# A change to a kernel

A Trainium2 kernel in Tile. Each change is traced through the code before it is run; then its result is given, and at the end why.

## The inputs

From the reference program:

~~~python
D_MODEL = 1024
BATCH = 1
SEQ = 512
DEPTH = 1
SSD_EXPAND = 2
D_INNER = SSD_EXPAND * D_MODEL
SSD_HEAD_DIM = 64
SSD_HEADS = D_INNER // SSD_HEAD_DIM
SSD_GROUPS = 4
SSD_HEADS_PER_GROUP = SSD_HEADS // SSD_GROUPS
D_STATE = 128
D_CONV = 5
SSD_CHUNK = 128
CONV_DIM = D_INNER + 2 * SSD_GROUPS * D_STATE
NORM_EPS = 1e-5
ATTN_HEAD_DIM = 64
DIL_PATTERNS = ((128, 1), (512, 4), (2048, 16))
N_PATTERNS = len(DIL_PATTERNS)
HEADS_PER_PATTERN = 4
ATTN_HEADS = N_PATTERNS * HEADS_PER_PATTERN
ATTN_WIDTH = ATTN_HEADS * ATTN_HEAD_DIM
ATTN_OUT_WIDTH = HEADS_PER_PATTERN * ATTN_HEAD_DIM
D_FF = 4 * D_MODEL
N_BRANCHES = 2
IN_SPLITS = (D_INNER, CONV_DIM, SSD_HEADS, SSD_HEADS, ATTN_WIDTH, ATTN_WIDTH, ATTN_WIDTH, N_BRANCHES * D_MODEL)
IN_COLS = sum(IN_SPLITS)
kernel_name = "hybrid_ssd_dilated_attn_gated_deepnorm"
_drawn_inputs = setup_inputs
def setup_inputs(seed: int = 0) -> dict:
    key = jax.random.key(seed)
    ks = jax.random.split(key, 24)
    beta = (8.0 * DEPTH) ** -0.25
    nrm = lambda k, shape: jax.random.normal(k, shape, dtype=jnp.float32)
    def dt_bias(k):
        dt = jnp.exp(jax.random.uniform(k, (SSD_HEADS,), minval=math.log(1e-3), maxval=math.log(1e-1)))
        return dt + jnp.log(-jnp.expm1(-dt))
    return {
        "x": nrm(ks[0], (BATCH, SEQ, D_MODEL)),
        "w_in": nrm(ks[1], (D_MODEL, IN_COLS)) * D_MODEL ** -0.5,
        "b_gate": 0.02 * nrm(ks[2], (N_BRANCHES * D_MODEL,)),
        "conv_w": nrm(ks[3], (D_CONV, CONV_DIM)) * D_CONV ** -0.5,
        "conv_b": 0.02 * nrm(ks[4], (CONV_DIM,)),
        "dt_bias_f": dt_bias(ks[5]),
        "dt_bias_b": dt_bias(ks[6]),
        "a_log_f": jnp.log(jax.random.uniform(ks[7], (SSD_HEADS,), minval=1.0, maxval=16.0)),
        "a_log_b": jnp.log(jax.random.uniform(ks[8], (SSD_HEADS,), minval=1.0, maxval=16.0)),
        "d_skip": 1.0 + 0.1 * nrm(ks[9], (SSD_HEADS,)),
        "ssd_norm_w": 1.0 + 0.1 * nrm(ks[10], (D_INNER,)),
        "w_proj_ssd": nrm(ks[11], (D_INNER, D_MODEL)) * D_INNER ** -0.5 * beta,
        "w_proj_attn": nrm(ks[12], (ATTN_OUT_WIDTH, D_MODEL)) * ATTN_OUT_WIDTH ** -0.5 * beta,
        "w_out": nrm(ks[13], (D_MODEL, D_MODEL)) * D_MODEL ** -0.5 * beta,
        "ln1_g": 1.0 + 0.1 * nrm(ks[14], (D_MODEL,)),
        "ln1_b": 0.02 * nrm(ks[15], (D_MODEL,)),
        "w_up": nrm(ks[16], (D_MODEL, D_FF)) * D_MODEL ** -0.5 * beta,
        "w_down": nrm(ks[17], (D_FF, D_MODEL)) * D_FF ** -0.5 * beta,
        "ln2_g": 1.0 + 0.1 * nrm(ks[18], (D_MODEL,)),
        "ln2_b": 0.02 * nrm(ks[19], (D_MODEL,)),
    }
def setup_inputs(seed=0):
    import zlib
    import numpy as np
    out = dict(_drawn_inputs(seed))
    spreads = {}
    factors = {'b_gate': 8.0,
     'conv_b': 8.0,
     'd_skip': 6.31,
     'ssd_norm_w': 3.61,
     'ln1_b': 2.86,
     'ln2_b': 2.859}
    for name, (base, spread) in spreads.items():
        noise = np.random.default_rng([zlib.crc32(name.encode()), seed]).standard_normal(out[name].shape)
        drawn = base * np.exp(spread * noise) if base else spread * noise
        out[name] = __import__('jax').numpy.asarray(drawn.astype(out[name].dtype))
    for name, factor in factors.items():
        out[name] = (out[name] * factor).astype(out[name].dtype)
    return out
~~~

## The kernel

This version passes the check below.

~~~python
import math
from contextlib import ExitStack
import numpy as np
import concourse.bass as bass
import concourse.tile as tile
from concourse import mybir
from concourse._compat import with_exitstack
F32 = mybir.dt.float32
F32R = mybir.dt.float32r
AF = mybir.ActivationFunctionType
ALU = mybir.AluOpType
AX = mybir.AxisListType
P = 128
S = 512
D = 1024
KT = D // P
NCH = S // P
HEADS = 32
GROUPS = 4
HD = 64
EPS = 1e-5
ALPHA = 2.0 ** 0.25
NEG = -1e30
NU, ND = 4, 4
QT = 1.36
CS = 3
WARM = 11
PRIO = 100
TAIL = 4
QT = 1.36
QUOTA = [4, 4, 5, 15]
V_CW, V_CB, V_BG, V_DSK, V_NW = 0, 120, 144, 160, 176
def f32(ap):
    return ap.bitcast(F32)
@with_exitstack
def hybrid_layer_kernel(ctx: ExitStack, tc: tile.TileContext, t: dict, out: bass.AP):
    nc = tc.nc
    act, dve, pool, pe, dma = nc.scalar, nc.vector, nc.gpsimd, nc.tensor, nc.sync
    const = ctx.enter_context(tc.tile_pool(name="const", bufs=1))
    wp = ctx.enter_context(tc.tile_pool(name="wp", bufs=2))
    dram = ctx.enter_context(tc.tile_pool(name="dram", bufs=1, space=bass.MemoryType.DRAM))
    tri = const.tile([P, 6, P], F32, name="tri")
    vec = const.tile([P, 192], F32, name="vec")
    dtv = const.tile([P, P], F32, name="dtv")
    epsv = const.tile([P, 32], F32, name="epsv")
    pool.memset(epsv[:, 0:1], 4.0 * EPS)
    pool.memset(epsv[:, 1:2], EPS)
    ident, t_le, t_ge, t_gt, t_lt, ones = (tri[:, i, :] for i in range(6))
    dr_acr = dram.tile([64, S], F32, name="dr_acr")
    dr_ear = dram.tile([64, S], F32, name="dr_ear")
    dr_qk = dram.tile([12, P, S], F32, name="dr_qk")
    dr_v = dram.tile([S, 768], F32, name="dr_v")
    dr_gate = dram.tile([16, P, S], F32, name="dr_gate")
    dr_st = dram.tile([S, 8], F32, name="dr_st")
    dr_w0 = dram.tile([S, 4], F32, name="dr_w0")
    fillers = [("q", j) for j in range(6)] + [("k", j) for j in range(6)] + [("g", j) for j in range(16)]
    def col_tile(kind, j):
        base = {"z": 0, "x": 16, "B": 32, "C": 36, "q": 40, "k": 46, "g": 52}[kind]
        return t["w_in"][base + j]
    class Stream:
        def __init__(self):
            self.srcs, self.raw, self.hl, self.n = [], {}, {}, 0
        def add(self, ap, width=1024, hold=None):
            self.srcs.append((ap, width, hold))
        def load(self, i):
            if i < len(self.srcs) and i not in self.raw:
                ap, width, hold = self.srcs[i]
                r = wp.tile([P, 1024], F32, name=f"wraw{i}", tag="wraw", bufs=3)
                dma.dma_start(r[:, :width], ap)
                self.raw[i] = r
        def prep(self, i):
            if i < len(self.srcs) and i not in self.hl:
                self.load(i)
                ap, width, hold = self.srcs[i]
                if hold and hold[0] not in held:
                    return
                r = self.raw[i]
                if hold:
                    h = held[hold[0]].tile([P, 1024], F32R, name=f"wh{i}", tag=f"h{hold[1]}", bufs=1)
                    l = held[hold[0]].tile([P, 1024], F32R, name=f"wl{i}", tag=f"l{hold[1]}", bufs=1)
                else:
                    h = wp.tile([P, 1024], F32R, name=f"wh{i}", tag="wh", bufs=2)
                    l = wp.tile([P, 1024], F32R, name=f"wl{i}", tag="wl", bufs=2)
                with tc.high_priority(PRIO):
                    act.copy(h[:, :width], r[:, :width])
                    dve.tensor_sub(l[:, :width], r[:, :width], f32(h[:, :width]))
                self.hl[i] = (h, l)
        def get(self, ahead=1):
            i = self.n
            self.n += 1
            self.prep(i)
            for j in range(i, i + 4):
                self.load(j)
            for j in range(i + 1, i + 1 + ahead):
                self.prep(j)
            return self.hl.pop(i)
    held = {}
    ws = Stream()
    def mm3(ps, ls, rs, first=True, last=True):
        n = len(ls)
        for i, ((lh, ll), (rh, rl)) in enumerate(zip(ls, rs)):
            pe.matmul(ps, lh, rh, start=(first and i == 0), stop=False)
            pe.matmul(ps, lh, rl, start=False, stop=False)
            ins = pe.matmul(ps, ll, rh, start=False, stop=(last and i == n - 1))
        return ins
    edge = ctx.enter_context(tc.tile_pool(name="edge", bufs=1, side="right"))
    edge.tile([P, 56], F32, name="edge")
    yp_ctx = ExitStack()
    yp = yp_ctx.enter_context(tc.tile_pool(name="yp", bufs=1, side="right"))
    ys = [yp.tile([P, S], F32, name=f"y{j}", tag="y", bufs=17) for j in range(16)]
    ps_ctx = ExitStack()
    psp = ps_ctx.enter_context(tc.tile_pool(name="psp", bufs=2, space=bass.MemoryType.PSUM))
    def ps_tile(tag, name, bufs):
        return psp.tile([P, 512], F32, name=name, tag=tag, bufs=bufs)
    pa = ExitStack()
    xp = pa.enter_context(tc.tile_pool(name="xp", bufs=1))
    sp = pa.enter_context(tc.tile_pool(name="sp", bufs=2))
    plan0 = [("B", 0), ("C", 0)] + [("x", j) for j in range(4)]
    mix = []
    nf = 0
    for g in range(GROUPS):
        conv = [] if g == 3 else [("B", g + 1), ("C", g + 1)] + [("x", 4 * g + 4 + j) for j in range(4)]
        light = [] if g else [("z", j) for j in range(4)]
        nz = [] if g == 3 else [("z", 4 * g + 4 + j) for j in range(4)]
        fl = fillers[nf:nf + QUOTA[g]]
        nf += QUOTA[g]
        while nz or fl:
            light += fl[:1] + nz[:1]
            fl, nz = fl[1:], nz[1:]
        seq, na, nb = [], len(light), len(conv)
        while light or conv:
            if light and (not conv or (na - len(light)) * (nb + 1) <= (nb - len(conv) + 1) * (na - 1)):
                seq.append(light.pop(0))
            else:
                seq.append(conv.pop(0))
        mix.append(seq)
    for k in range(KT):
        ws.add(t["w_vd"][k], 832)
    for k, j in plan0 + mix[0] + mix[1] + mix[2] + mix[3]:
        ws.add(col_tile(k, j))
    xh = [xp.tile([P, S], F32R, name=f"xh{k}") for k in range(KT)]
    xl = [xp.tile([P, S], F32R, name=f"xl{k}") for k in range(KT)]
    xs_hl = list(zip(xh, xl))
    warm = sp.tile([P, S], mybir.dt.bfloat16, name="warm", tag="sq", bufs=2)
    dve.memset(warm, 0.0)
    ps_w = ps_tile("tp", "ps_warm", 3)
    for _ in range(WARM):
        pe.matmul(ps_w, warm[:, :P], warm, start=True, stop=True)
    xr = []
    for k in range(KT):
        xr.append(sp.tile([P, S], F32, name=f"xr{k}", tag="x", bufs=8))
        dma.dma_start(xr[k], t["xT"][:, k, :])
        if k < 3:
            ws.load(k)
    dma.dma_start(vec, t["vec"])
    dma.dma_start(dtv, t["dtv"].to_broadcast([P, P]))
    dma.dma_start(tri, t["tri"])
    def split_x(k):
        if k < KT:
            with tc.high_priority(PRIO):
                act.copy(xh[k], xr[k])
                dve.tensor_sub(xl[k], xr[k], f32(xh[k]))
    dve.tensor_scalar(vec[:, V_CW:V_DSK], vec[:, V_CW:V_DSK], 0.5, None, op0=ALU.mult)
    tok = const.tile([P, NCH, P], F32, name="tok")
    acr = const.tile([P, NCH, 64], F32, name="acr")
    wdec = const.tile([P, NCH, 64], F32, name="wdec")
    etot = const.tile([P, NCH, 64], F32, name="etot")
    def v_dt_stage():
        pv = [ps_tile("mm", f"ps_va{i}", 3) for i in range(3)] + [ps_tile("tp", "ps_va3", 3)]
        pd = [ps_tile("tp", f"ps_vb{i}", 3) for i in range(2)] + [ps_tile("y", f"ps_vb{i}", 2) for i in (2, 3)]
        split_x(0)
        ws.prep(0)
        split_x(1)
        for k in range(KT):
            wh, wl = ws.get()
            split_x(k + 2)
            for i in range(NCH):
                xk = [(xh[k][:, i * P:(i + 1) * P], xl[k][:, i * P:(i + 1) * P])]
                mm3(pv[i], xk, [(wh[:, :512], wl[:, :512])], k == 0, k == KT - 1)
                mm3(pd[i][:, :320], xk, [(wh[:, 512:832], wl[:, 512:832])], k == 0, k == KT - 1)
        na = sp.tile([P, 64], F32, name="na", tag="acc", bufs=2)
        act.activation(na, dtv[:, 64:128], AF.Exp)
        dve.tensor_scalar(na, na, -1.0, None, op0=ALU.mult)
        tl = lambda n: sp.tile([P, NCH, 64], F32, name="dt" + n, tag=n, bufs={"G1": 4, "U": 2, "sq": 2}.get(n, 1))
        xb, e, w1, d1 = tl("G1"), tl("G2"), tl("U"), tl("sq")
        for i in range(NCH):
            dve.tensor_add(xb[:, i, :], pd[i][:, 256:320], dtv[:, 0:64])
            vs = sp.tile([P, 2, S], F32, name=f"vs{i}", tag="bc", bufs=2).rearrange("p a s -> p (a s)")
            act.copy(vs[:, 512:768], pd[i][:, 0:256])
            act.copy(vs[:, 0:512], pv[i])
            dma.dma_start(dr_v[i * P:(i + 1) * P, :], vs[:, :768])
        act.activation(e, xb, AF.Abs)
        act.activation(e, e, AF.Exp, scale=-1.0)
        dve.tensor_scalar(w1, e, 1.0, None, op0=ALU.add)
        dve.scalar_tensor_tensor(e, w1, -1.0, e, op0=ALU.add, op1=ALU.subtract)
        act.activation(w1, w1, AF.Ln)
        act.activation(d1, w1, AF.Exp, scale=-1.0)
        dve.tensor_mul(e, e, d1)
        dve.tensor_sub(w1, w1, e)
        dve.scalar_tensor_tensor(tok[:, :, 0:64], xb, 0.0, w1, op0=ALU.max, op1=ALU.add)
        dve.tensor_mul(tok[:, :, 64:128], tok[:, :, 0:64], na.unsqueeze(1).to_broadcast([P, NCH, 64]))
    def cumsum_stage():
        pc = ps_tile("tp", "ps_cum", 3)
        p4 = pc.rearrange("p (a c m) -> p a c m", a=2, c=NCH)
        af, ab = tok[:, :, 64:96], tok[:, :, 96:128]
        pe.matmul(p4[:, 0, :, 0:32], t_le, af, start=True, stop=True)
        pe.matmul(p4[:, 0, :, 32:64], t_ge, ab, start=True, stop=True)
        pe.matmul(p4[:, 1, :, 0:32], t_gt, af, start=True, stop=True)
        pe.matmul(p4[:, 1, :, 32:64], t_lt, ab, start=True, stop=True)
        act.copy(acr, p4[:, 0])
        act.activation(wdec, p4[:, 1], AF.Exp)
        dve.tensor_mul(wdec, wdec, tok[:, :, 0:64])
        pq = ps_tile("tp", "ps_tot", 3)
        pe.matmul(pq[:, :256].rearrange("p (c m) -> p c m", c=NCH), ones, tok[:, :, 64:128], start=True, stop=True)
        act.activation(etot.rearrange("p c m -> p (c m)"), pq[:, :256], AF.Exp)
        pr = ps_tile("tp", "ps_row", 3)
        for c in range(NCH):
            pe.transpose(pr[:64, c * P:(c + 1) * P], acr[:, c, :], ident)
        dve.tensor_scalar(acr[:, :, 32:64], acr[:, :, 32:64], -1.0, None, op0=ALU.mult)
        rows = sp.tile([64, S], F32, name="rows", tag="xw", bufs=1)
        act.copy(rows, pr[:64, :])
        dma.dma_start(dr_acr, rows)
        erows = sp.tile([64, S], F32, name="erows", tag="xwh", bufs=2)
        act.activation(erows, pr[:64, :], AF.Exp)
        dma.dma_start(dr_ear, erows)
    fm = {}
    def conv_silu(ps, ci, dst):
        w = lambda k: vec[:, V_CW + ci * 5 + k:V_CW + ci * 5 + k + 1]
        acc = sp.tile([P, S], F32, name=f"acc{ci}", tag="acc", bufs=2)
        act.activation(acc, ps, AF.Identity, bias=vec[:, V_CB + ci:V_CB + ci + 1], scale=w(2))
        for k, (o0, o1, i0, i1) in ((0, (2, S, 0, S - 2)), (1, (1, S, 0, S - 1)), (3, (0, S - 1, 1, S)), (4, (0, S - 2, 2, S))):
            dve.scalar_tensor_tensor(acc[:, o0:o1], ps[:, i0:i1], w(k), acc[:, o0:o1], op0=ALU.mult, op1=ALU.add)
        act.activation(dst, acc, AF.Tanh)
        dve.scalar_tensor_tensor(dst, dst, 1.0, acc, op0=ALU.add, op1=ALU.mult)
    def tile_task(kind, j):
        wh, wl = ws.get()
        ps = ps_tile("mm", f"ps_{kind}{j}", 3)
        for k in range(0, KT, 2):
            last_mm[0] = mm3(ps, [(wh[:, q * P:(q + 1) * P], wl[:, q * P:(q + 1) * P]) for q in (k, k + 1)], xs_hl[k:k + 2], k == 0, k == KT - 2)
            if k < KT - 2:
                yield QT
        evict(kind, j, ps)
        yield QT
    def evict(kind, j, ps):
        if kind == "x":
            dst = sp.tile([P, S], F32, name=f"x{j}", tag="x", bufs=8)
            conv_silu(ps, j, dst)
            fm["x", j] = dst
        elif kind in "BC":
            dst = sp.tile([P, S], F32, name=f"{kind}{j}", tag=kind, bufs=2)
            conv_silu(ps, (16 if kind == "B" else 20) + j, dst)
            fm[kind, j] = dst
        elif kind == "z":
            th = ys[j]
            act.activation(th, ps, AF.Tanh, scale=0.5)
            dve.scalar_tensor_tensor(th, th, 1.0, ps, op0=ALU.add, op1=ALU.mult)
        elif kind == "g":
            st = xp.tile([P, S], F32, name=f"g{j}", tag="stage", bufs=2)
            act.activation(st, ps, AF.Tanh, scale=0.5, bias=vec[:, V_BG + j:V_BG + j + 1])
            dma.dma_start(dr_gate[j], st)
        else:
            st = xp.tile([P, S], F32, name=f"{kind}{j}", tag="stage", bufs=2)
            sc = 0.125 if kind == "q" else 1.0
            if j < 2:
                act.activation(st, ps, AF.Copy, scale=sc)
            else:
                act.activation(st.rearrange("p (r i) -> p i r", r=4), ps.rearrange("p (i r) -> p i r", r=4), AF.Copy, scale=sc)
            dma.dma_start(dr_qk[{"q": 0, "k": 6}[kind] + j], st)
    last_mm = [None]
    def bg(seq):
        for k, j in seq:
            yield from tile_task(k, j)
    ch = lambda c: slice(c * P, (c + 1) * P)
    h3 = lambda ap: ap.rearrange("p (h d) -> p h d", h=8)
    tail = {}
    def norm(g):
        sq = tail[g]
        ps = ps_tile("tp", f"ps_ms{g}", 3)
        for c in range(NCH):
            pe.matmul(ps[:, c:c + 1], sq[:, ch(c)], ones[:, 0:1], start=True, stop=True)
        rr = sp.tile([P, NCH], F32, name=f"rr{g}", tag="rr", bufs=1)
        act.activation(rr, ps[:, 0:NCH], AF.Sqrt, bias=epsv[:, 0:1], scale=1.0 / 512.0)
        dve.reciprocal(rr, rr)
        yield 6.0
        ps = ps_tile("tp", f"ps_rr{g}", 3)
        for c in range(NCH):
            pe.matmul(ps[:, ch(c)], rr[:, c:c + 1].to_broadcast([P, P]), ident, start=True, stop=True)
        for j in range(4 * g, 4 * g + 4):
            dve.scalar_tensor_tensor(ys[j], ys[j], vec[:, V_NW + j:V_NW + j + 1], ps, op0=ALU.mult, op1=ALU.mult)
    def y_out(g, pr, xt, ms, be, sqs):
        j = 4 * g + pr
        py = ps_tile("y", f"ps_y{j}", 2)
        for c in range(NCH):
            for hh in range(2):
                hs = slice((pr * 2 + hh) * HD, (pr * 2 + hh + 1) * HD)
                pe.matmul(py[hh * HD:(hh + 1) * HD, ch(c)], xt[c][:, hs], ms[hh][:, ch(c)], start=True, stop=True)
        yt = sp.tile([P, S], F32, name=f"yt{j}", tag="acc", bufs=2)
        dve.scalar_tensor_tensor(yt, fm["x", j], vec[:, V_DSK + j:V_DSK + j + 1], py, op0=ALU.mult, op1=ALU.add)
        pool.tensor_add(yt, yt, be[:, 0, :])
        dve.tensor_mul(ys[j], ys[j], yt)
        sq = sp.tile([P, S], F32, name=f"sq{j}", tag="sq", bufs=2)
        act.activation(sq, ys[j], AF.Square)
        if pr:
            pool.tensor_add(sq, sq, sqs[-1])
        sqs.append(sq)
        tail[g] = sq
    late = [None]
    def ssd(g):
        xs = [fm["x", 4 * g + j] for j in range(4)]
        B, C = fm["B", g], fm["C", g]
        ps = ps_tile("tp", f"ps_bt{g}", 3)
        for c in range(NCH):
            pe.transpose(ps[:, ch(c)], B[:, ch(c)], ident)
        bth = sp.tile([P, S], F32R, name=f"bth{g}", tag="bth", bufs=1)
        btl = sp.tile([P, S], F32R, name=f"btl{g}", tag="btl", bufs=1)
        act.copy(bth, ps)
        dve.tensor_sub(btl, ps, f32(bth))
        ps = ps_tile("tp", f"ps_cb{g}", 3)
        for c in range(NCH):
            pe.matmul(ps[:, ch(c)], B[:, ch(c)], C[:, ch(c)], start=True, stop=True)
        cb = []
        for i, m in enumerate((t_le, t_ge)):
            cbm = sp.tile([P, NCH, P], F32, name=f"cb{i}_{g}", tag=f"cb{i}", bufs=1)
            dve.tensor_mul(cbm, ps.rearrange("p (c l) -> p c l", c=NCH), m.unsqueeze(1).to_broadcast([P, NCH, P]))
            cb.append(cbm)
        yield 3.0 if g else 10.0
        if late[0]:
            y_out(*late[0])
        yield 1.5
        xt = []
        for c in range(NCH):
            ps = ps_tile("tp", f"ps_xt{g}_{c}", 3)
            for j in range(4):
                pe.transpose(ps[:, ch(j)], xs[j][:, ch(c)], ident)
            xtok = sp.tile([P, S], F32, name=f"xt{g}_{c}", tag="xt", bufs=4)
            act.copy(xtok, ps)
            xt.append(xtok)
            yield 1.0
        bc = lambda ap: ap.unsqueeze(2).to_broadcast([P, 8, HD])
        prev = {}
        nrm = norm(g - 1) if g else iter(())
        steps = [(i, d, i if d == 0 else 3 - i) for i in range(3) for d in range(2)]
        xws = []
        def weigh(i, d, c):
            hs = slice(d * 32 + g * 8, d * 32 + g * 8 + 8)
            xw = sp.tile([P, S], F32, name=f"xw{g}_{d}_{c}", tag="xw", bufs=1)
            dve.tensor_mul(h3(xw), h3(xt[c]), bc(wdec[:, c, hs]))
            xwh = sp.tile([P, S], F32R, name=f"xwh{g}_{d}_{c}", tag="xwh", bufs=2)
            xwl = sp.tile([P, S], F32R, name=f"xwl{g}_{d}_{c}", tag="xwl", bufs=2)
            ins = act.copy(xwh, xw)
            dve.tensor_sub(xwl, xw, f32(xwh))
            xws.append((xwh, xwl))
            return ins
        weigh(*steps[0])
        for n, (i, d, c) in enumerate(steps):
            hs = slice(d * 32 + g * 8, d * 32 + g * 8 + 8)
            if n < 5:
                ins = weigh(*steps[n + 1])
            yield 3.0
            ps = ps_tile("tp", f"ps_st{g}_{d}_{c}", 3)
            mm3(ps, [(bth[:, ch(c)], btl[:, ch(c)])], [xws[n]])
            nx = c + 1 if d == 0 else c - 1
            pv = sp.tile([P, S], F32, name=f"pv{g}_{d}_{nx}", tag="pv", bufs=6)
            if i == 0:
                act.copy(pv, ps)
            else:
                pool.tensor_mul(h3(pv), h3(prev[d, c]), bc(etot[:, c, hs]))
                dve.tensor_add(pv, pv, ps)
            prev[d, nx] = pv
            if n in (2, 5):
                next(nrm, None)
        yield 2.0
        def head(pr, hh, bcs):
            h = g * 8 + pr * 2 + hh
            U = sp.tile([P, S], F32, name=f"U{h}", tag="U", bufs=2)
            G1 = sp.tile([P, S], F32, name=f"G1_{h}", tag="G1", bufs=4)
            G2 = sp.tile([P, S], F32, name=f"G2_{h}", tag="G2", bufs=1)
            for c in range(NCH):
                act.activation(U[:, ch(c)], bcs[1][:, hh, ch(c)], AF.Identity, bias=acr[:, c, 32 + h:33 + h])
            for c in range(NCH):
                dve.scalar_tensor_tensor(U[:, ch(c)], bcs[0][:, hh, ch(c)], acr[:, c, h:h + 1], U[:, ch(c)], op0=ALU.subtract, op1=ALU.min)
            act.activation(U, U, AF.Exp)
            for c in range(NCH):
                act.activation(G1[:, ch(c)], cb[0][:, c, :], AF.Copy, scale=tok[:, c, h:h + 1])
                act.activation(G2[:, ch(c)], cb[1][:, c, :], AF.Copy, scale=tok[:, c, 32 + h:33 + h])
            dve.tensor_add(G1, G1, G2)
            dve.tensor_mul(G1, G1, U)
            return G1
        sqs = []
        pend = None
        for pr in range(4):
            h0 = g * 8 + pr * 2
            j = 4 * g + pr
            bcs = []
            for d in range(2):
                b2 = sp.tile([P, 2, S], F32, name=f"bc{g}_{pr}_{d}", tag="bc", bufs=2)
                dma.dma_start(b2, dr_acr[d * 32 + h0:d * 32 + h0 + 2, :].rearrange("(o h) s -> o h s", o=1).to_broadcast([P, 2, S]))
                bcs.append(b2)
            be = sp.tile([P, 2, S], F32, name=f"be{g}_{pr}", tag="be", bufs=2)
            for hh in range(2):
                dma.dma_start(be[hh * HD:(hh + 1) * HD], dr_ear.rearrange("(d h) s -> h d s", d=2)[h0 + hh:h0 + hh + 1].to_broadcast([HD, 2, S]))
            po = [ps_tile("tp", f"ps_yo{j}_{d}", 3) for d in range(2)]
            for d in range(2):
                for c in range(1 - d, NCH - d):
                    pe.matmul(po[d][:, ch(c)], prev[d, c][:, pr * P:(pr + 1) * P], C[:, ch(c)], start=True, stop=True)
            dve.tensor_mul(be[:, 0, P:], be[:, 0, P:], po[0][:, P:])
            dve.tensor_mul(be[:, 0, :P], be[:, 1, :P], po[1][:, :P])
            dve.tensor_mul(be[:, 1, P:S - P], be[:, 1, P:S - P], po[1][:, P:S - P])
            pool.tensor_add(be[:, 0, P:S - P], be[:, 0, P:S - P], be[:, 1, P:S - P])
            ms = []
            with tc.issue_after(ins.ins):
                ms.append(head(pr, 0, bcs))
            yield 7.0
            if pend:
                y_out(*pend)
            ms.append(head(pr, 1, bcs))
            yield 7.0
            pend = (g, pr, xt, ms, be, sqs)
        late[0] = pend
    def run(a, b, ta, tb):
        ua = ub = 0.0
        a, b = iter(a), iter(b)
        la = lb = True
        while la or lb:
            if la and (not lb or ua / ta <= ub / tb):
                try:
                    ua += next(a)
                except StopIteration:
                    la = False
            else:
                try:
                    ub += next(b)
                except StopIteration:
                    lb = False
    v_dt_stage()
    for n, _ in enumerate(bg(plan0)):
        if n == 4 * CS + 3:
            with tc.issue_after(last_mm[0].ins):
                cumsum_stage()
    with tc.manual_schedule(engines={mybir.EngineType.PE}):
        for g in range(GROUPS):
            rest = len(mix[g]) - (TAIL if g == 3 else 0)
            run(ssd(g), bg(mix[g][:rest]), 86.5 if g else 93.5, 4 * QT * rest)
        y_out(*late[0])
        for n, (k, j) in enumerate(mix[3][rest:]):
            for _ in tile_task(k, j):
                pass
            if n == 0:
                nrm = norm(3)
            if n in (1, 2):
                next(nrm, None)
    pa.close()
    a_order = [(d, i) for i in range(2) for d in range(3)] + [(d, i) for d in range(3, 8) for i in range(2)]
    for n, (d, i) in enumerate(a_order):
        if n == 12:
            for q in range(2):
                ws.add(t["w_pa"][q], hold=("wb", q))
        ws.add(t["w_ps"][d, i])
    for k in range(4):
        ws.add(t["w_out"][k])
        ws.add(t["w_out"][4 + k], hold=("wo", k))
        ws.add(t["w_up"][k], hold=("wu", k))
    mp = ExitStack()
    mx = mp.enter_context(tc.tile_pool(name="mx", bufs=1, reuse_waits="tile"))
    mixa = [mx.tile([P, S], F32, name=f"mixa{d}", tag="mix", bufs=9) for d in range(8)]
    mixl = []
    ath = [mx.tile([P, S], F32R, name=f"ath{i}") for i in range(2)]
    atl = [mx.tile([P, S], F32R, name=f"atl{i}") for i in range(2)]
    yhp = yp_ctx.enter_context(tc.tile_pool(name="yhp", bufs=1, side="right", reuse_waits="tile"))
    gp = yp_ctx.enter_context(tc.tile_pool(name="gp", bufs=2, side="right", reuse_waits="tile"))
    yh = [yhp.tile([P, S], F32R, name=f"yh{j}") for j in range(16)]
    yl = []
    for j in range(16):
        yl.append(yp.tile([P, S], F32R, name=f"yl{j}", tag="y", bufs=17))
        act.copy(yh[j], ys[j])
        dve.tensor_sub(yl[j], ys[j], f32(yh[j]))
    y_hl = list(zip(yh, yl))
    at_ctx = ExitStack()
    ap = at_ctx.enter_context(tc.tile_pool(name="ap", bufs=1, reuse_waits="tile"))
    def attention():
        vc = ap.tile([P, 4, 512], F32, name="vc")
        acs = [ap.tile([P, S], F32, name=f"ac{i}", tag="vf", bufs=2) for i in range(2)]
        v0 = ap.tile([P, 5, 256], F32, name="v0")
        qk = {}
        def load_qk(n):
            qk[n] = [ap.tile([P, S], F32, name=f"{x}{n}", tag=x, bufs=2) for x in "qk"]
            dma.dma_start(qk[n][0], dr_qk[n])
            dma.dma_start(qk[n][1], dr_qk[6 + n])
        load_qk(0)
        b0 = ap.tile([P, 4, 256], F32, name="b0")
        dma.dma_start(b0, t["bias0"])
        load_qk(1)
        b12 = ap.tile([P, 8, P], F32, name="b12")
        dma.dma_start(b12, t["bias12"])
        st0 = ap.tile([P, NCH, 2, 4], F32, name="st0")
        stc = ap.tile([P, 2, 2, 4, 4], F32, name="stc")
        nm0 = ap.tile([P, NCH, 4], F32, name="nm0")
        nmc = ap.tile([P, 2, 4, 4], F32, name="nmc")
        pt0 = {}
        ptc = {}
        kr = [(max(0, P * b - 64), min(S, P * b + 192)) for b in range(NCH)]
        yield 4.0
        def pair_tiles(n, name):
            tag, bufs = (("tp", 3), ("y", 2))[n]
            return [ps_tile(tag, f"{name}_{hh}", bufs) for hh in range(2)]
        for i in range(2):
            qf, kf = qk[i]
            for bp in range(2):
                pss = pair_tiles(bp, f"ps_s0_{i}{bp}")
                for bb in range(2):
                    b = bp * 2 + bb
                    k0, k1 = kr[b]
                    o = k0 - (P * b - 64)
                    for hh in range(2):
                        pr = slice(hh * HD, (hh + 1) * HD)
                        pe.matmul(pss[hh][:, bb * 256 + o:bb * 256 + o + k1 - k0], qf[pr, b * P:(b + 1) * P], kf[pr, k0:k1], start=True, stop=True)
                for hh in range(2):
                    jj = 2 * i + hh
                    for bb in range(2):
                        b = bp * 2 + bb
                        k0, k1 = kr[b]
                        w, o = k1 - k0, k0 - (P * b - 64)
                        pt = ap.tile([P, 256], F32, name=f"pt0_{jj}{b}")
                        dve.tensor_add(pt[:, :w], pss[hh][:, bb * 256 + o:bb * 256 + o + w], b0[:, jj, o:o + w])
                        dve.reduce_max(st0[:, b, 0, jj:jj + 1], pt[:, :w], axis=AX.X)
                        nm = nm0[:, b, jj:jj + 1]
                        dve.tensor_scalar(nm, st0[:, b, 0, jj:jj + 1], -1.0, None, op0=ALU.mult)
                        act.activation(pt[:, :w], pt[:, :w], AF.Exp, bias=nm, accum_out=st0[:, b, 1, jj:jj + 1])
                        pt0[jj, b] = pt
                yield 3.5
        dma.dma_start(vc, dr_v.rearrange("(i r) d -> i r d", r=4)[:, :, 0:512])
        dma.dma_start(v0[:, 1:4, :], dr_v[64:448, 512:768].rearrange("(c p) d -> p c d", p=P))
        dma.dma_start(v0[0:64, 0, :], dr_v[0:64, 512:768])
        dma.dma_start(v0[0:64, 4, :], dr_v[448:512, 512:768])
        dma.dma_start(dr_st.rearrange("(b p) m -> p b m", p=P), st0.rearrange("p b a j -> p b (a j)"))
        for gg in range(2):
            for i in range(2):
                tl = 2 + gg * 2 + i
                load_qk(tl)
                qf, kf = qk[tl]
                pss = pair_tiles(i, f"ps_s{tl}")
                for r in range(4):
                    rs = slice(r * P, (r + 1) * P)
                    for hh in range(2):
                        pr = slice(hh * HD, (hh + 1) * HD)
                        pe.matmul(pss[hh][:, rs], qf[pr, rs], kf[pr, rs], start=True, stop=True)
                for hh in range(2):
                    jj = i * 2 + hh
                    pt = ap.tile([P, 4, P], F32, name=f"pt{tl}_{hh}")
                    dve.tensor_add(pt, pss[hh].rearrange("p (r k) -> p r k", r=4), b12[:, gg * 4 + jj:gg * 4 + jj + 1, :].to_broadcast([P, 4, P]))
                    ms = stc[:, gg, 0, :, jj]
                    dve.reduce_max(ms, pt, axis=AX.X)
                    nm = nmc[:, gg, jj, :]
                    dve.tensor_scalar(nm, ms, -1.0, None, op0=ALU.mult)
                    for r in range(4):
                        act.activation(pt[:, r, :], pt[:, r, :], AF.Exp, bias=nm[:, r:r + 1], accum_out=stc[:, gg, 1, r, jj:jj + 1])
                    ptc[gg, jj] = pt
                yield 4.0
        s0 = ap.tile([P, 4, 2, 4], F32, name="s0")
        dma.dma_start(s0, dr_st.rearrange("(i r) (a j) -> i r a j", r=4, a=2))
        mxx = ap.tile([P, 4, 4], F32, name="mxx")
        m = [s0[:, :, 0, :], stc[:, 0, 0], stc[:, 1, 0]]
        den = [s0[:, :, 1, :], stc[:, 0, 1], stc[:, 1, 1]]
        dve.tensor_tensor(mxx, m[1], m[2], op=ALU.max)
        dve.tensor_tensor(mxx, mxx, m[0], op=ALU.max)
        wg = ap.tile([P, 3, 4, 4], F32, name="wg")
        td = ap.tile([P, 3, 4, 4], F32, name="td")
        for q in range(3):
            dve.tensor_sub(wg[:, q], m[q], mxx)
        act.activation(wg, wg, AF.Exp)
        for q in range(3):
            dve.tensor_mul(td[:, q], wg[:, q], den[q])
        dve.tensor_add(td[:, 0], td[:, 0], td[:, 1])
        dve.tensor_add(td[:, 0], td[:, 0], td[:, 2])
        dve.reciprocal(td[:, 0], td[:, 0])
        for q in range(3):
            dve.tensor_mul(wg[:, q], wg[:, q], td[:, 0])
        dma.dma_start(dr_w0.rearrange("(i r) j -> i r j", r=4), wg[:, 0])
        w0 = ap.tile([P, NCH, 4], F32, name="w0")
        dma.dma_start(w0, dr_w0.rearrange("(b p) j -> p b j", p=P))
        yield 9.0
        pcl, pn = {}, {}
        nt = [0]
        def tt_tile(name):
            nt[0] += 1
            return ap.tile([P, 4, P], F32, name=name, tag=("q", "k", "tt")[nt[0] % 3], bufs=2)
        def class_t(i, hh, gg):
            jj = 2 * i + hh
            pt = ptc[gg, jj]
            dve.tensor_mul(pt, pt, wg[:, 1 + gg, :, jj].unsqueeze(2).to_broadcast([P, 4, P]))
            ps = ps_tile("tp", f"ps_pt{gg}_{jj}", 3)
            for r in range(4):
                pe.transpose(ps[:, r * P:(r + 1) * P], pt[:, r, :], ident)
            tt = tt_tile(f"tt{gg}_{jj}")
            act.copy(tt.rearrange("p r q -> p (r q)"), ps)
            return tt
        def class_v(i, ptt):
            pcl[i] = ps_tile("y", f"ps_ac{i}", 2)
            for r in range(4):
                for gg in range(2):
                    for hh in range(2):
                        v = vc[:, r, (gg * 2 + i) * P + hh * HD:(gg * 2 + i) * P + (hh + 1) * HD]
                        pe.matmul(pcl[i][hh * HD:(hh + 1) * HD, r * P:(r + 1) * P], v, ptt[hh, gg][:, r, :], start=(gg == 0), stop=(gg == 1))
        cuts = [[(0, 64, 0), (64, 192, 1)], [(0, 128, 1), (128, 256, 2)], [(0, 128, 2), (128, 256, 3)], [(0, 128, 3), (128, 192, 4)]]
        def near_t(i, b):
            w = kr[b][1] - kr[b][0]
            for hh in range(2):
                pt = pt0[2 * i + hh, b]
                dve.tensor_scalar(pt[:, :w], pt[:, :w], w0[:, b, 2 * i + hh:2 * i + hh + 1], None, op0=ALU.mult)
            ps = ps_tile("tp", f"ps_pn{i}_{b}", 3)
            tt = tt_tile(f"tn{i}_{b}")
            for hh in range(2):
                for q, (c0, c1, ck) in enumerate(cuts[b]):
                    pe.transpose(ps[:c1 - c0, (q * 2 + hh) * P:(q * 2 + hh + 1) * P], pt0[2 * i + hh, b][:, c0:c1], ident)
            if all(c1 - c0 == P for c0, c1, _ in cuts[b]):
                act.copy(tt.rearrange("p r q -> p (r q)"), ps)
            else:
                for q, (c0, c1, ck) in enumerate(cuts[b]):
                    act.copy(tt[:c1 - c0, 2 * q:2 * q + 2, :], ps[:c1 - c0, q * 256:(q + 1) * 256].rearrange("p (h q) -> p h q", h=2))
            return tt
        def near_v(i, b, tt):
            if b == 0:
                pn[i] = ps_tile("y", f"ps_an{i}", 2)
            for q, (c0, c1, ck) in enumerate(cuts[b]):
                for hh in range(2):
                    pr = slice(hh * HD, (hh + 1) * HD)
                    n = c1 - c0
                    pe.matmul(pn[i][pr, b * P:(b + 1) * P], v0[:n, ck, (2 * i + hh) * HD:(2 * i + hh + 1) * HD], tt[:n, q * 2 + hh, :], start=(q == 0), stop=(q == 1))
            if b == NCH - 1:
                merge(i)
        def merge(i):
            ac = acs[i]
            act.copy(ac.rearrange("p (i r) -> p i r", r=4), pcl[i].rearrange("p (r i) -> p i r", r=4))
            dve.tensor_add(ac, ac, pn[i])
            act.copy(ath[i], ac)
            dve.tensor_sub(atl[i], ac, f32(ath[i]))
        todo = []
        def later():
            while todo:
                todo.pop(0)()
        for i in range(2):
            tts = {}
            for hh in range(2):
                for gg in range(2):
                    tts[hh, gg] = class_t(i, hh, gg)
                    yield 1.4
            later()
            todo.append(lambda i=i, tts=tts: class_v(i, tts))
            for b in range(NCH):
                tt = near_t(i, b)
                yield 2.4
                later()
                todo.append(lambda i=i, b=b, tt=tt: near_v(i, b, tt))
        later()
    ps_a = {}
    def proj_a(d, i):
        wh, wl = ws.get()
        if i == 0:
            ps_a[d] = ps_tile("mm", f"ps_pa{d}", 3)
        ps = ps_a[d]
        for k in range(0, 8, 2):
            mm3(ps, [(wh[:, q * P:(q + 1) * P], wl[:, q * P:(q + 1) * P]) for q in (k, k + 1)], y_hl[i * 8 + k:i * 8 + k + 2], first=(i == 0 and k == 0), last=(i == 1 and k == 6))
            if k < 6:
                yield QT
        if i == 1:
            ga = gp.tile([P, S], F32, name=f"ga{d}", tag="ga", bufs=3)
            dma.dma_start(ga, dr_gate[d])
            dve.scalar_tensor_tensor(mixa[d], ga, 1.0, ps, op0=ALU.add, op1=ALU.mult)
        yield QT
    def proj_b(d):
        wh, wl = wb[d // 4]
        o = (d % 4) * 2
        gb = gp.tile([P, S], F32, name=f"gb{d}", tag="ga", bufs=3)
        dma.dma_start(gb, dr_gate[8 + d])
        ps = ps_tile("tp", f"ps_pb{d}", 3)
        mm3(ps, [(wh[:, (o + k) * P:(o + k + 1) * P], wl[:, (o + k) * P:(o + k + 1) * P]) for k in range(2)], list(zip(ath, atl)))
        mb = gp.tile([P, S], F32, name=f"mb{d}", tag="ga", bufs=3)
        dve.scalar_tensor_tensor(mb, gb, 1.0, ps, op0=ALU.add, op1=ALU.mult)
        dve.tensor_add(mb, mb, mixa[d])
        mixl.append(mx.tile([P, S], F32R, name=f"mixl{d}", tag="mix", bufs=9))
        act.copy(mixh[d], mb)
        dve.tensor_sub(mixl[d], mb, f32(mixh[d]))
    def proj_bg(order):
        for d, i in order:
            yield from proj_a(d, i)
    with tc.manual_schedule(engines={mybir.EngineType.PE}):
        run(attention(), proj_bg(a_order[:12]), 73.0, 48 * QT)
    at_ctx.close()
    mh = mp.enter_context(tc.tile_pool(name="mh", bufs=1, reuse_waits="tile"))
    mixh = [mh.tile([P, S], F32R, name=f"mixh{d}") for d in range(8)]
    held["wo"] = mp.enter_context(tc.tile_pool(name="wop", bufs=1, reuse_waits="tile"))
    wb_ctx = ExitStack()
    held["wb"] = wb_ctx.enter_context(tc.tile_pool(name="wbp", bufs=1, reuse_waits="tile"))
    wb = [ws.get() for _ in range(2)]
    for d, i, bs in ((6, 0, (0, 1)), (6, 1, (2, 3)), (7, 0, (4, 5)), (7, 1, (6, 7))):
        for _ in proj_a(d, i):
            pass
        for q in bs:
            proj_b(q)
    wb_ctx.close()
    yp_ctx.close()
    ps_ctx.close()
    lp = ctx.enter_context(tc.tile_pool(name="lp", bufs=1, side="right", reuse_waits="tile"))
    h1 = [lp.tile([P, D], F32, name=f"h1_{i}") for i in range(4)]
    hth = lp.tile([P, KT, S], F32R, name="hth")
    htl = lp.tile([P, KT, S], F32R, name="htl")
    lng = []
    def load_ln(i):
        g = lp.tile([P, 2, D], F32, name=f"ln{i}", tag="ln", bufs=1)
        dma.dma_start(g, t["ln"][2 * i:2 * i + 2].rearrange("(o a) d -> o a d", o=1).to_broadcast([P, 2, D]))
        return g
    def layer_norm(r, g, eps, tag):
        st = lp.tile([P, 2, 6], F32, name=f"st{tag}", tag="bst", bufs=2)
        mv = lp.tile([P, 32], F32, name=f"mv{tag}", tag="bmv", bufs=2)
        for i in range(2):
            dve.bn_stats(st[:, i, :], r[:, i * 512:(i + 1) * 512])
        dve.bn_aggr(mv[:, 0:2], st)
        act.activation(mv[:, 1:2], mv[:, 1:2], AF.Sqrt, bias=epsv[:, eps:eps + 1])
        dve.reciprocal(mv[:, 1:2], mv[:, 1:2])
        dve.scalar_tensor_tensor(r, r, mv[:, 0:1], g[:, 0, :], op0=ALU.subtract, op1=ALU.mult)
        dve.scalar_tensor_tensor(r, r, mv[:, 1:2], g[:, 1, :], op0=ALU.mult, op1=ALU.add)
    for f in range(2):
        for i in range(16):
            if f or i >= NU:
                ws.add(t["w_up"][f * 16 + i])
        for c in range(2):
            for i in range(8):
                ws.add(t["w_dn"][f, c, i], hold=("dn", i) if (f, c) == (1, 1) and i >= 8 - ND else None)
    pw = ctx.enter_context(tc.tile_pool(name="pw", bufs=1, space=bass.MemoryType.PSUM, reuse_waits="tile"))
    def bank(n, name):
        return pw.tile([P, 512], F32, name=name, tag=f"b{n}", bufs=1)
    rot = [3, 4, 0, 1, 6, 7, 5, 2]
    nrot = [0]
    def next_bank(name):
        nrot[0] += 1
        return bank(rot[(nrot[0] - 1) % 8], name)
    pso_b = [(6, 7), (5, 2), (3, 4), (0, 1)]
    pso_t = [bank(n, f"ps_o{n}") for n in range(8)]
    pso = [[pso_t[n] for n in b] for b in pso_b]
    def out_mm(i, k, wh, wl):
        ts_ = slice(i * P, (i + 1) * P)
        for c in range(2):
            cs = slice(c * 512, (c + 1) * 512)
            mm3(pso[i][c], [(mixh[k][:, ts_], mixl[k][:, ts_])], [(wh[:, cs], wl[:, cs])], first=(k == 0), last=(k == KT - 1))
    wu_ctx = ExitStack()
    held["wu"] = wu_ctx.enter_context(tc.tile_pool(name="wu", bufs=1, side="right", reuse_waits="tile"))
    wo, wu = [], []
    for k in range(4):
        w = ws.get(3)
        wo.append(ws.get(2))
        wu.append(ws.get(1))
        for i in range(4):
            out_mm(i, k, *w)
        if k == 0:
            g1 = load_ln(0)
        dma.dma_start(h1[k], t["x"][k * P:(k + 1) * P, :])
    def out_tail(i):
        for k in range(4):
            out_mm(i, 4 + k, *wo[k])
        for c in range(2):
            cs = slice(c * 512, (c + 1) * 512)
            dve.scalar_tensor_tensor(h1[i][:, cs], h1[i][:, cs], 2.0 * ALPHA, pso[i][c], op0=ALU.mult, op1=ALU.add)
        layer_norm(h1[i], g1, 0, f"a{i}")
    def h1_transpose(i):
        ts_ = slice(i * P, (i + 1) * P)
        for q in range(2):
            ps = bank(pso_b[i][q], f"ps_ht{i}{q}")
            for k in range(4):
                pe.transpose(ps[:, k * P:(k + 1) * P], h1[i][:, (q * 4 + k) * P:(q * 4 + k + 1) * P], ident)
            hs = hth[:, q * 4:q * 4 + 4, ts_]
            p3 = ps.rearrange("p (k s) -> p k s", k=4)
            act.copy(hs, p3)
            dve.tensor_sub(htl[:, q * 4:q * 4 + 4, ts_], p3, f32(hs))
    ht_hl = [(hth[:, k, :], htl[:, k, :]) for k in range(KT)]
    pre = []
    def up_mm(ps, wh, wl, ts_):
        mm3(ps[:, ts_], [(wh[:, k * P:(k + 1) * P], wl[:, k * P:(k + 1) * P]) for k in range(KT)], [(h[:, ts_], l[:, ts_]) for h, l in ht_hl])
    def up_first(i):
        pre.append(bank((6, 7, 5, 2)[i], f"ps_u0_{i}"))
        up_mm(pre[i], *wu[i], slice(0, 256))
    out_tail(0)
    out_tail(1)
    out_tail(2)
    h1_transpose(0)
    out_tail(3)
    h1_transpose(1)
    up_first(0)
    up_first(1)
    h1_transpose(2)
    up_first(2)
    up_first(3)
    h1_transpose(3)
    mp.close()
    fp = ctx.enter_context(tc.tile_pool(name="fp", bufs=1, reuse_waits="tile"))
    def ln_half(i, c, mv):
        cs = slice(c * 512, (c + 1) * 512)
        dve.scalar_tensor_tensor(h1[i][:, cs], h1[i][:, cs], mv[:, 0:1], g2[:, 0, cs], op0=ALU.subtract, op1=ALU.mult)
        dve.scalar_tensor_tensor(h1[i][:, cs], h1[i][:, cs], mv[:, 1:2], g2[:, 1, cs], op0=ALU.mult, op1=ALU.add)
        dma.dma_start(out[i * P:(i + 1) * P, cs], h1[i][:, cs])
    st2 = [lp.tile([P, 3, 6], F32, name=f"st2_{i}") for i in range(4)]
    for f in range(2):
        ff = []
        if f == 0:
            g2 = load_ln(1)
        for i in range(16):
            if f == 0 and i < NU:
                ps = pre[i]
                up_mm(ps, *wu[i], slice(256, 512))
            else:
                ps = next_bank(f"ps_u{f}_{i}")
                up_mm(ps, *ws.get(), slice(0, 512))
            rl = fp.tile([P, S], F32, name=f"rl{f}_{i}", tag="rl", bufs=2)
            fh = fp.tile([P, S], F32R, name=f"fh{f}_{i}", tag="fh", bufs=17)
            fl = fp.tile([P, S], F32R, name=f"fl{f}_{i}", tag="fl", bufs=17)
            act.activation(rl, ps, AF.Relu)
            dve.tensor_mul(rl, rl, rl)
            act.copy(fh, rl)
            dve.tensor_sub(fl, rl, f32(fh))
            ff.append((fh, fl))
        if f == 0:
            wu_ctx.close()
            held["dn"] = ctx.enter_context(tc.tile_pool(name="dn", bufs=1, side="right", reuse_waits="tile"))
        for c in range(2):
            cs = slice(c * 512, (c + 1) * 512)
            tail = ND if (f, c) == (1, 1) else 0
            pss = [[next_bank(f"ps_d{f}_{c}_{i}_{q}") for q in range(2 if tail and i == 3 else 1)] for i in range(4)]
            def down_mm(i, kp, w, parts=(0, 1)):
                ts_ = slice(i * P, (i + 1) * P)
                n = 512 // len(pss[i])
                for q in range(len(pss[i])):
                    if q in parts:
                        for kk in range(2):
                            k = kp * 2 + kk
                            ws_ = slice(kk * 512 + q * n, kk * 512 + q * n + n)
                            mm3(pss[i][q][:, :n], [(ff[k][0][:, ts_], ff[k][1][:, ts_])], [(w[0][:, ws_], w[1][:, ws_])], first=(k == 0), last=(k == 15))
            for kp in range(8 - tail):
                w = ws.get()
                for i in range(4):
                    down_mm(i, kp, w)
            wt = [ws.get() for _ in range(tail)]
            for i in range(4):
                for part in ((0,), (1,)) if len(pss[i]) > 1 else ((0, 1),):
                    for q in range(tail):
                        down_mm(i, 8 - tail + q, wt[q], part)
                if f == 0:
                    dve.scalar_tensor_tensor(h1[i][:, cs], h1[i][:, cs], ALPHA, pss[i][0], op0=ALU.mult, op1=ALU.add)
                else:
                    n = 512 // len(pss[i])
                    for q, ps in enumerate(pss[i]):
                        hs = slice(c * 512 + q * n, c * 512 + q * n + n)
                        dve.tensor_add(h1[i][:, hs], h1[i][:, hs], ps[:, :n])
                        dve.bn_stats(st2[i][:, c + q, :], h1[i][:, hs])
                if tail:
                    mv = lp.tile([P, 32], F32, name=f"mvb{i}", tag="bmv", bufs=2)
                    dve.bn_aggr(mv[:, 0:2], st2[i][:, :2 + i // 3, :])
                    act.activation(mv[:, 1:2], mv[:, 1:2], AF.Sqrt, bias=epsv[:, 1:2])
                    dve.reciprocal(mv[:, 1:2], mv[:, 1:2])
                    ln_half(i, 0, mv)
                    ln_half(i, 1, mv)
def _constants():
    i = np.arange(P)
    le = (i[:, None] <= i[None, :]).astype(np.float32)
    ge, gt, lt = le.T, 1.0 - le, 1.0 - le.T
    tri = np.stack([np.eye(P), le, ge, gt, lt, np.ones((P, P))], axis=1).astype(np.float32)
    slopes = (2.0 ** (-8.0 * np.arange(1, 13) / 12)).astype(np.float32)
    d0 = np.abs(np.arange(256)[None, :] - 64 - i[:, None])
    b0 = np.where(d0[:, None, :] <= 64, -slopes[None, :4, None] * d0[:, None, :].astype(np.float32), NEG)
    dc = np.abs(i[:, None] - i[None, :])
    b1 = np.where(dc[:, None, :] <= 64, -slopes[None, 4:8, None] * (4 * dc)[:, None, :].astype(np.float32), NEG)
    ok2 = (i[:, None] % 4 == i[None, :] % 4)[:, None, :]
    b2 = np.where(ok2, -slopes[None, 8:12, None] * (4 * dc)[:, None, :].astype(np.float32), NEG)
    return tri, b0.astype(np.float32), np.concatenate([b1, b2], axis=1).astype(np.float32)
def _layout(a):
    c = np.ascontiguousarray
    def cols(w):
        k, n = w.shape
        return c(w.reshape(k // P, P, n // P, P).transpose(2, 1, 0, 3)).reshape(n // P, P, k)
    x = a["x"][0]
    w = a["w_in"]
    o = {}
    o["x"] = c(x)
    o["xT"] = c(x.T.reshape(KT, P, S).transpose(1, 0, 2))
    o["w_in"] = cols(np.concatenate([w[:, :5120], w[:, 5184:6720], w[:, 7488:]], axis=1))
    o["w_vd"] = c(np.concatenate([w[:, 6976:7488], w[:, 6720:6976], w[:, 5120:5184]], axis=1)).reshape(KT, P, 832)
    pp = lambda v: v.reshape(-1, P).T
    cw = a["conv_w"].T.reshape(24, P, 5).transpose(1, 0, 2).reshape(P, 120)
    dsk = np.repeat(a["d_skip"], HD)
    o["vec"] = c(np.concatenate([cw, pp(a["conv_b"]), pp(a["b_gate"]), pp(dsk), pp(a["ssd_norm_w"])], axis=1))
    o["dtv"] = c(np.concatenate([a["dt_bias_f"], a["dt_bias_b"], a["a_log_f"], a["a_log_b"]])).reshape(1, P)
    o["w_ps"] = c(cols(a["w_proj_ssd"]).reshape(8, P, 2, D).transpose(0, 2, 1, 3))
    o["w_pa"] = c(cols(a["w_proj_attn"]).reshape(2, 4, P, 256).transpose(0, 2, 1, 3)).reshape(2, P, 1024)
    o["w_out"] = c(a["w_out"].reshape(KT, P, D))
    o["w_up"] = cols(a["w_up"])
    o["w_dn"] = c(a["w_down"].reshape(2, 8, 2, P, 2, 512).transpose(0, 4, 1, 3, 2, 5)).reshape(2, 2, 8, P, 1024)
    o["ln"] = c(np.stack([a["ln1_g"], a["ln1_b"], a["ln2_g"], a["ln2_b"]]))
    o["tri"], o["bias0"], o["bias12"] = _constants()
    return o
def kernel(**inputs):
    import concourse.bacc as _bacc
    from concourse.bass_utils import run_bass_kernel_spmd as _run
    nc = _bacc.Bacc("TRN2", target_bir_lowering=False, num_devices=1)
    arrays, aps = {}, {}
    for name, a in _layout({k: np.asarray(v) for k, v in inputs.items()}).items():
        arrays[f"in_{name}_dram"] = a
        aps[name] = nc.dram_tensor(f"in_{name}_dram", a.shape, mybir.dt.from_np(a.dtype), kind="ExternalInput").ap()
    out = nc.dram_tensor("out_0_dram", (S, D), F32, kind="ExternalOutput").ap()
    with tile.TileContext(nc) as tc:
        hybrid_layer_kernel(tc, aps, out)
    r = _run(nc, [arrays], core_ids=[0])
    return np.asarray(r.results[0]["out_0_dram"]).reshape(1, S, D)
~~~

## The check

Each version is built for the chip and then run in the instruction-level simulator with its race detector on. The run must end, and the outputs must be finite and agree with the reference within bounds. A version can fail by a data race, a semaphore race, a deadlock, NaN or inf, wrong values, a read of memory that it has not written, or a refusal by the build. The simulator fills memory that was never written with NaN and refuses most reads of bytes that still belong to an earlier tile. Tile gives a tile its slot at its first write; tiles of one tag take their slots in the order in which the code first writes them, while other ready work may be reordered; a deadlock over slots is found when the kernel is built. The race detector takes semaphore waits and drains, with what follows from them, as order. Queue order serves between TensorE's matmuls and transposes, except in the row-tile case below; on another engine it does not order a compute instruction's write after an earlier compute instruction's read, whatever the distance. It also counts as data races, when nothing orders them, two engines on one PSUM bank and 32-partition quadrant, reads included; two matmuls from different row tiles of one tiling mode into one bank and quadrant; and two Pool instructions in which different Q7 cores both read or both write the same 16 partitions, the cores being counted from each operand's start partition. A wait on an engine's compute instruction covers its earlier compute instructions. Most reads of SBUF or PSUM bytes last written under another tensor's name are refused, padding included.

## Change 1, to the kernel above

~~~diff
--- before.py
+++ after.py
@@ -94,6 +94,11 @@
             for j in range(i + 1, i + 1 + ahead):
                 self.prep(j)
             return self.hl.pop(i)
+    def transpose2(outs, ins):
+        lo, hi = slice(0, 64), slice(64, 128)
+        for ra, rb in ((lo, hi), (hi, lo)):
+            pe.transpose(outs[0][:, ra], ins[0][ra, :], ident[ra, ra])
+            pe.transpose(outs[1][:, rb], ins[1][rb, :], ident[rb, rb])
     held = {}
     ws = Stream()
     def mm3(ps, ls, rs, first=True, last=True):
@@ -328,14 +333,15 @@
             y_out(*late[0])
         yield 1.5
         xt = []
-        for c in range(NCH):
-            ps = ps_tile("tp", f"ps_xt{g}_{c}", 3)
+        for c in (0, 2):
+            pss = [ps_tile("tp", f"ps_xt{g}_{c + q}", 3) for q in range(2)]
             for j in range(4):
-                pe.transpose(ps[:, ch(j)], xs[j][:, ch(c)], ident)
-            xtok = sp.tile([P, S], F32, name=f"xt{g}_{c}", tag="xt", bufs=4)
-            act.copy(xtok, ps)
-            xt.append(xtok)
-            yield 1.0
+                transpose2([ps[:, ch(j)] for ps in pss], [xs[j][:, ch(c + q)] for q in range(2)])
+            for q in range(2):
+                xtok = sp.tile([P, S], F32, name=f"xt{g}_{c + q}", tag="xt", bufs=4)
+                act.copy(xtok, pss[q])
+                xt.append(xtok)
+            yield 2.0
         bc = lambda ap: ap.unsqueeze(2).to_broadcast([P, 8, HD])
         prev = {}
         nrm = norm(g - 1) if g else iter(())
@@ -763,10 +769,10 @@
         layer_norm(h1[i], g1, 0, f"a{i}")
     def h1_transpose(i):
         ts_ = slice(i * P, (i + 1) * P)
-        for q in range(2):
-            ps = bank(pso_b[i][q], f"ps_ht{i}{q}")
-            for k in range(4):
-                pe.transpose(ps[:, k * P:(k + 1) * P], h1[i][:, (q * 4 + k) * P:(q * 4 + k + 1) * P], ident)
+        pss = [bank(pso_b[i][q], f"ps_ht{i}{q}") for q in range(2)]
+        for k in range(4):
+            transpose2([ps[:, k * P:(k + 1) * P] for ps in pss], [h1[i][:, (q * 4 + k) * P:(q * 4 + k + 1) * P] for q in range(2)])
+        for q, ps in enumerate(pss):
             hs = hth[:, q * 4:q * 4 + 4, ts_]
             p3 = ps.rearrange("p (k s) -> p k s", k=4)
             act.copy(hs, p3)
~~~

### Trace

1. The diff, hunk by hunk.
- Hunk 1 adds `transpose2`: four PE transposes, each reading 64 partitions of an input (`ins[.][ra, :]`, `ident[ra, ra]`) and writing 64 columns of a PSUM tile.
- Hunk 2, in `ssd`: the `xt` loop runs c = 0, 2, holds two `tp` PSUM tiles (bufs 3), then makes two copies into tag `xt` (bufs 4), and yields 2.0 twice in place of 1.0 four times.
- Hunk 3, `h1_transpose`: both banks `pso_b[i]` (tags `b{n}`, bufs 1) are taken first, then transposes, then the copies into `hth`/`htl`.

2. Shapes and values of `transpose2`. With `ra = lo`, the input is `[64, 128]` at partitions 0-63 and the identity slice is `ident[0:64, 0:64]`. The output `outs[0][:, 0:64]` is `[128, 64]` fp32. So out[m, n] = in[n, m] for n in 0..63. With `ra = hi`, the input is at partitions 64-127, and `ident[64:128, 64:128]` is again a 64×64 identity at partitions 64-127. It gives out[m, 64+n] = in[64+n, m]. The two halves form the full 128×128 transpose. `outs[1]` gets the same halves in the other order. Run in order, the values equal the old ones.

3. Operand legality. Both SBUF operands of one transpose start at the same partition, 0 or 64. The output starts at PSUM partition 0, is fp32, and spans 256 bytes of one bank. The Trainium skill, "TensorE: Matmul & The Clock Gate", states that the row tile position follows the start partition of the operands, at 0/32/64/96, and the column position follows the output's start. So a `lo` transpose is row tile (0, 0) and a `hi` transpose is row tile (64, 0), both with K = 64 and 128 output partitions. These positions are legal. `ident` is written by `dma.dma_start(tri, t["tri"])` under the name `tri`, all 128 partitions, before any use.

4. The issue sequence on PE in `ssd(0)`, c = 0. Call `ps_xt0_0` bank A and `ps_xt0_1` bank B. They are live together, so they are different banks.
- j = 0, #1: A cols 0-63, rows lo, reads `x0[0:64, 0:128]`
- #2: B cols 64-127, rows hi, reads `x0[64:128, 128:256]`
- #3: A cols 64-127, rows hi
- #4: B cols 0-63, rows lo
- j = 1, #5: A cols 128-191, lo; #6: B cols 192-255, hi; #7: A cols 192-255, hi; #8: B cols 128-191, lo
- j = 3, last: #13 A cols 384-447 lo, #14 B 448-511 hi, #15 A 448-511 hi, #16 B 384-447 lo.

Neighbouring instructions always differ in bank: A, B, A, B. But each bank receives both row tiles. Bank A sees lo (#1), hi (#3), lo (#5), hi (#7). Every output covers 128 partitions, so all four quadrants of the bank are written each time.

5. Question: does anything order #1 against #3? Both are PE instructions. The check's rule is that queue order serves between TensorE instructions except across row tiles. It counts two matmuls from different row tiles of one tiling mode into one bank and quadrant as a race. #1 and #3 have the same tiling mode (K = 64, M = 128), different row tiles, the same bank and the same quadrants. A transpose is a matmul in transpose mode, so the rule covers it. Disjoint columns do not help. The Trainium skill, "PSUM — Partial Sum Buffer", says different row tiles may not access one bank at the same time and that software must synchronise them. It reports error 1004 for such pairs at 4 or more fp32 columns, and here there are 64.

6. Does #2 in between, or a wait, close it? #2 shares the row tile hi with #3 and follows #1, so a chain #1 → #2 → #3 might seem to give order. But #1 → #3 itself crosses row tiles within one bank and quadrant, and the check withholds queue order exactly there. So the chain does not help. The detector accepts semaphore waits and drains and what follows from them. #3 reads `x0[64:128, 0:128]` and `ident`. Its waits are on the DVE write that finishes `conv_silu` and on the `tri` DMA, and neither follows from #1. Tile gives two TensorE instructions into one PSUM tile queue order only, and the safe form is one PSUM tile per row tile. No line in `transpose2` adds a wait, drain or manual dependency. `tc.manual_schedule` on PE fixes issue order, which is the very order the rule declines. The attention code shows the contrast: `pss[hh]` takes `qf[pr, ...]` with `pr` tied to `hh`, so each bank there sees one row tile only. In `transpose2` the pairing flips on the second trip `(hi, lo)`. The pair #1/#3 is unordered on every schedule, and so is #2/#4 on bank B.

7. Slots of `tp` (3). Before the loop in group 0, `ps_bt0` is released by the `bth`/`btl` split and `ps_cb0` by the two `cbm` products. None of those readers needs a later PE instruction. c = 0 takes two slots. c = 2 takes the third slot and one freed by `act.copy(xtok, pss[q])`, which needs only the 16 earlier transposes and an `xt` slot. Background `tile_task` work uses tag `mm`. No cycle forms over PSUM.

8. Slots of `xt` (4). Four tiles per group as before, first written in order 0, 1, 2, 3, so `xt[c]` keeps its index. For g ≥ 1 the old `xt` tiles are last read by `y_out(*late[0])`, which stands before the loop in PE order. The yields sum to 2.0 + 2.0 = 4.0, equal to four times 1.0, so the totals 86.5 and 93.5 still match. Only the interleaving in `run` shifts slightly. Each `act.copy` reads all 512 columns, and step 4 shows columns 0-511 of both banks written on all partitions.

9. `h1_transpose(0)`. Banks `b6` and `b7` were held by `pso[0]`, released by the two `scalar_tensor_tensor` reads in `out_tail(0)`, which come earlier in the code. For i = 1, 2, 3 the pairs (5, 2), (3, 4), (0, 1) are freed by `out_tail(1..3)`, each written before its transpose. `up_first` takes b6, b7, b5, b2 after those copies. Taking both banks at once adds no cycle. Values: `pss[q]` column block k receives the transpose of `h1[i][:, (4q+k)*128 : ...]`, as before. The same lo/hi alternation lands in each bank, so the fault of step 6 repeats here, later.

10. Weighing. Values, operand legality, coverage and slots all close. The one fault is two row tiles writing one PSUM bank and quadrant with only queue order between them. It is first met at #1/#3 in `ps_xt0_0` in `ssd(0)`, and again in every group and in `h1_transpose`. It arises on every schedule. The forecast is a data race reported by the detector.

Verdict before the run: it fails with a data race (chance of passing: 10 in 100).

### Result

The version failed with a data race.

~~~text
PsumBankConflict: PSUM bank conflict (core 0): PE WRITE(ps_xt0_0_835) and the earlier PE WRITE(ps_xt0_0_835) both use PSUM bank 0, partitions 0-31, and nothing orders them: the earlier instruction is PE instruction #430 and engine PE is only synchronized with PE instructions through #399. PSUM collision: two Tensor Engine matmuls from different row tiles (stationary operands at SBUF partitions 0 and 64, tiling mode 64x128) write the same PSUM bank quadrant (partitions 0-127 and 0-127) without ordering. The PE array runs different row tiles of one tiling mode concurrently; on trn2 this is NRT error 1004 (PSUM_COLLISION) at 4 or more fp32 columns per matmul and silently wrong sums at 1-2 columns.
Prior Instruction I-837 :  PE Matmult out=[dt.float32@ps_xt0_0_835_set:[[512, 128], [1, 64]]] in=[dt.float32@tri_63_set:[[768, 64], [1, 64]], dt.float32@x0_584_set:[[512, 64], [1, 128]]] start_tensor_calc=True stop_tensor_calc=True is_transpose=True tile_size=(64, 128) tile_position=(0, 0) 
Current Instruction I-839 :  PE Matmult out=[dt.float32@ps_xt0_0_835_set+64:[[512, 128], [1, 64]]] in=[dt.float32@tri_63_set+49216:[[768, 64], [1, 64]], dt.float32@x0_584_set+32768:[[512, 64], [1, 128]]] start_tensor_calc=True stop_tensor_calc=True is_transpose=True tile_size=(64, 128) tile_position=(64, 0) 
~~~

## Trying a fix

Steps 5 and 6 already found this fault: I-837 and I-839 are its #1 and #3, operands at partitions 0 and 64, both writing `ps_xt0_0_835`, with PE synchronized only through #399. A repair must give each row tile its own bank, also in `h1_transpose`.

~~~diff
--- before.py
+++ after.py
@@ -95,9 +95,9 @@
                 self.prep(j)
             return self.hl.pop(i)
-    def transpose2(outs, ins):
-        lo, hi = slice(0, 64), slice(64, 128)
-        for ra, rb in ((lo, hi), (hi, lo)):
-            pe.transpose(outs[0][:, ra], ins[0][ra, :], ident[ra, ra])
-            pe.transpose(outs[1][:, rb], ins[1][rb, :], ident[rb, rb])
+    def transpose2(outs, ins, k):
+        for q in range(2):
+            o = q * 256 + k * 64
+            for ps, r in zip(outs, (slice(0, 64), slice(64, 128))):
+                pe.transpose(ps[:, o:o + 64], ins[q][r, :], ident[r, r])
     held = {}
     ws = Stream()
@@ -337,8 +337,10 @@
             pss = [ps_tile("tp", f"ps_xt{g}_{c + q}", 3) for q in range(2)]
             for j in range(4):
-                transpose2([ps[:, ch(j)] for ps in pss], [xs[j][:, ch(c + q)] for q in range(2)])
+                transpose2(pss, [xs[j][:, ch(c + q)] for q in range(2)], j)
             for q in range(2):
                 xtok = sp.tile([P, S], F32, name=f"xt{g}_{c + q}", tag="xt", bufs=4)
-                act.copy(xtok, pss[q])
+                x4 = xtok.rearrange("p (j r n) -> p j r n", j=4, r=2)
+                for r in range(2):
+                    act.copy(x4[:, :, r, :], pss[r][:, q * 256:(q + 1) * 256].rearrange("p (j n) -> p j n", j=4))
                 xt.append(xtok)
             yield 2.0
@@ -769,13 +771,13 @@
         layer_norm(h1[i], g1, 0, f"a{i}")
     def h1_transpose(i):
-        ts_ = slice(i * P, (i + 1) * P)
         pss = [bank(pso_b[i][q], f"ps_ht{i}{q}") for q in range(2)]
         for k in range(4):
-            transpose2([ps[:, k * P:(k + 1) * P] for ps in pss], [h1[i][:, (q * 4 + k) * P:(q * 4 + k + 1) * P] for q in range(2)])
-        for q, ps in enumerate(pss):
-            hs = hth[:, q * 4:q * 4 + 4, ts_]
-            p3 = ps.rearrange("p (k s) -> p k s", k=4)
+            transpose2(pss, [h1[i][:, (q * 4 + k) * P:(q * 4 + k + 1) * P] for q in range(2)], k)
+        for r, ps in enumerate(pss):
+            ts_ = slice(i * P + r * 64, i * P + r * 64 + 64)
+            hs = hth[:, :, ts_]
+            p3 = ps.rearrange("p (k s) -> p k s", k=KT)
             act.copy(hs, p3)
-            dve.tensor_sub(htl[:, q * 4:q * 4 + 4, ts_], p3, f32(hs))
+            dve.tensor_sub(htl[:, :, ts_], p3, f32(hs))
     ht_hl = [(hth[:, k, :], htl[:, k, :]) for k in range(KT)]
     pre = []
~~~

Each bank now receives one row tile, and its 2 × 4 blocks of 64 columns fill exactly 512. A reused bank is ordered by the wait on its readers. The new risk is the regrouping: `xt` interleaves halves through two copies, while `hth` and `htl` take eight blocks of 64 tokens per bank. All columns are still written, tags and slot counts are unchanged, and the values match by index, so a pass is likely. Chance of passing: 90 in 100.

The patched version passed the check.

The run confirms that one row tile per bank removes the conflict in `ssd`, and that the regrouped values agree with the reference; the patched version was not run on a chip. The patch cures the fault and keeps the paired half transposes. A separate bank for each row tile is one repair and not, as the try put it, the only one: a wait or drain that orders the two row tiles within one bank would also meet the rule. It gives up the single copy per `xt` tile: two `act.copy` calls now fill each one. The hunk in `h1_transpose` was not tested alone, so its need is not proven by a run.

## Why change 1 failed

The deciding rule is that different row tiles of one tiling mode may not write one bank and quadrant unordered, whatever the columns. The message states it, and the Trainium skill, "PSUM — Partial Sum Buffer", agrees. The original kernel transposed whole 128-row blocks, a single row tile. Message and skill both give error 1004 at 4 or more fp32 columns, and these write 64, so a chip would likely raise it too (not run).

The trace in hindsight. Steps 5 and 6 decided it and hold: the first applies the rule to #1 and #3, and the second shows that #2 cannot bridge them across row tiles. Step 6 leaned on how Tile orders two PE writes, which the printed code does not show, and the message confirms it. Step 3's claim that the positions are legal is borne out, since the build accepted the half transposes. Step 8 is right that the sum of the yields is unchanged, but that sum does not match the totals 86.5 and 93.5: the yields in `ssd` add up to 84.5 and, for group 0, 91.5, before and after the change. Nothing turned on it. The repeat in `h1_transpose` from step 9 was not reached by the failing run, and the patched version removes it.

To carry over. When a change splits a PE transpose or matmul into row tiles (operands starting at different partitions, such as 0 and 64), list for each PSUM bank and quadrant which row tiles write it. Alternating banks between neighbouring instructions does not help if one bank and quadrant receives two row tiles of one tiling mode with no wait or drain that orders them.
